# A change to a kernel

A Trainium2 kernel in Tile. Each change is traced through the code before it is run; then its result is given, and at the end why.

## The inputs

From the reference program:

~~~python
D_MODEL = 1024
BATCH = 1
SEQ = 2048
DEPTH = 1
DEC_BATCH = 8
DEC_SEQ = 16
PAST_LEN = 2048
CHUNK = 64
S5_GROUP = 16
S5_GROUPS = 32
S5_WIDTH = S5_GROUP * S5_GROUPS
S5_STATE = 64
LRU_WIDTH = D_MODEL
LRU_HEADS = 16
LRU_HEAD_DIM = LRU_WIDTH // LRU_HEADS
LRU_C = 8.0
CONV_W = 4
IN_COLS = 2 * S5_WIDTH + 2 * LRU_WIDTH + 2 * D_MODEL
EPS = 1e-6
DT_MIN = 1e-3
DT_MAX = 1e-1
kernel_name = 'hybrid_s5_rglru_stream_step'
~~~

The reference program's inputs, by name, type and shape:

~~~text
x_prompt: float32 [1, 2048, 1024]
x_sample: float32 [8, 16, 1024]
state_s5: float32 [1, 8, 32, 64, 2]
state_lru: float32 [1, 8, 1024]
state_conv: float32 [1, 8, 3, 1024]
ln_gain: float32 [1, 1024]
w_in: float32 [1, 1024, 5120]
s5_lambda_re: float32 [1, 32, 64]
s5_lambda_im: float32 [1, 32, 64]
s5_log_dt: float32 [1, 32]
s5_b_re: float32 [1, 32, 64, 16]
s5_b_im: float32 [1, 32, 64, 16]
s5_c_re: float32 [1, 32, 16, 64]
s5_c_im: float32 [1, 32, 16, 64]
s5_d: float32 [1, 32, 16]
w_glu: float32 [1, 512, 512]
b_glu: float32 [1, 512]
conv_w: float32 [1, 4, 1024]
conv_b: float32 [1, 1024]
lru_wa: float32 [1, 16, 64, 64]
lru_ba: float32 [1, 16, 64]
lru_wx: float32 [1, 16, 64, 64]
lru_bx: float32 [1, 16, 64]
lru_lambda: float32 [1, 1024]
w_pa: float32 [1, 512, 1024]
w_pb: float32 [1, 1024, 1024]
w_out: float32 [1, 1024, 1024]
final_gain: float32 [1024]
~~~

## The kernel

This version passes the check below. Parts that the changes do not touch are left out, as marked.

~~~python
import math
from contextlib import ExitStack
import numpy as np
import concourse.bass as bass
from concourse import mybir
F32 = mybir.dt.float32
F16 = mybir.dt.float16
I32 = mybir.dt.int32
AF = mybir.ActivationFunctionType
ALU = mybir.AluOpType
MUL, ADD, SUB, MAX, MIN = ALU.mult, ALU.add, ALU.subtract, ALU.max, ALU.min
PSUM = bass.MemoryType.PSUM
DRAM = bass.MemoryType.DRAM
P = 128
D = 1024
KB = D // P
SEQ = 2048
NS, SS = 8, 16
# ... lines 19 to 25 stand in the diff
C_UA, C_ZA, C_UB, C_ZB, C_GA, C_GB = 0, 512, 1024, 2048, 3072, 4096
WS = 2.0 ** 8
YS = 2.0 ** 4
LS = 2.0 ** -5
US = 2.0 ** 6
WBS = 2.0 ** 12
VS = 2.0 ** 8
WCS = 2.0 ** 8
# ... lines 34 to 36 left out
def build(tc, I, O):
    nc = tc.nc
    V, S, G, PE, SP = nc.vector, nc.scalar, nc.gpsimd, nc.tensor, nc.sync
    def tt(out, a, b, op):
        V.tensor_tensor(out=out, in0=a, in1=b, op=op)
    def stt(out, a, s, b, op0, op1):
        V.scalar_tensor_tensor(out=out, in0=a, scalar=s, in1=b, op0=op0, op1=op1)
    def ts(out, a, s1, s2=None, op0=MUL, op1=None):
        if op1 is None:
            V.tensor_scalar(out=out, in0=a, scalar1=s1, scalar2=None, op0=op0)
        else:
            V.tensor_scalar(out=out, in0=a, scalar1=s1, scalar2=s2, op0=op0, op1=op1)
    def act(out, a, f, **kw):
# ... lines 50 to 57 stand in the diff
        cp = es.enter_context(tc.tile_pool(name="cp", bufs=1))
        wp = es.enter_context(tc.tile_pool(name="wp", bufs=1))
        def ps(tag, shape=(P, 512)):
            bufs = {"mm": 4, "a": 2, "b": 2}[tag]
            return psp.tile(list(shape), F32, tag=tag, name="ps_" + tag, bufs=bufs)
# ... lines 63 to 67 left out
        SP.dma_start(out=ident, in_=I["c_ident"])
        sgn = cp.tile([P, 1], F32, name="sgn")
        hpi = cp.tile([P, 1], F32, name="hpi")
        V.memset(hpi, math.pi / 2)
# ... lines 72 to 78 left out
        uD = dr.tile([512 * 8, 544], F16, name="uD")
        parD = dr.tile([16, P, NPAR], F32, name="parD")
        kpD = dr.tile([16, 2, 16, 2, 384], F16, name="kpD")
# ... lines 82 to 84 left out
        w_in = I["w_in"][0]
        def wcol(ap, c, nk):
            return ap[:, c:c + P].rearrange("(k p) c -> p k c", p=P)[:, 0:nk]
        def wsplit(dst, raw, nk):
            scopy(dst[:, 0:nk, 0], raw[:, 0:nk], WS)
            stt(dst[:, 0:nk, 1], raw[:, 0:nk], WS, dst[:, 0:nk, 0], MUL, SUB)
        class Stream:
            def __init__(self, jobs):
                self.jobs, self.raw, self.sp, self.nl, self.ns = jobs, {}, {}, 0, 0
            def load(self):
                if self.nl < len(self.jobs):
                    src, nk = self.jobs[self.nl]
                    r = wp.tile([P, KB, P], F32, tag="wraw", name="wraw", bufs=2)
                    SP.dma_start(out=r[:, 0:nk], in_=src)
                    self.raw[self.nl] = r
                    self.nl += 1
            def split(self):
                if self.ns < len(self.jobs):
                    w = wp.tile([P, KB, 2, P], F16, tag="wsp", name="wsp", bufs=3)
# ... lines 104 to 116 stand in the diff
            V.reciprocal(out=r, in_=r)
            ts(ss, ss, 1.0 / D, EPS, MUL, ADD)
            tt(t, r, r, MUL)
            tt(t, t, ss, MUL)
            ts(t, t, -0.5, 1.5, MUL, ADD)
            tt(r, r, t, MUL)
        hT = []
        def gemm(p, W, rhs, nk):
            for k in range(nk):
                xh, xl = rhs(k)
                PE.matmul(p, lhsT=W[:, k, 0], rhs=xh, start=(k == 0), stop=False)
                PE.matmul(p, lhsT=W[:, k, 0], rhs=xl, start=False, stop=False)
                PE.matmul(p, lhsT=W[:, k, 1], rhs=xh, start=False, stop=(k == nk - 1))
        def proj(W, n, tag="mm"):
            w = TILES[n][1]
            p = ps(tag)[:, :w]
            gemm(p, W, lambda k: (hT[n][:, k, 0], hT[n][:, k, 1]), KB)
            return p
        def transp(out, in_):
            k = in_.shape[0]
            PE.matmul(out, lhsT=in_, rhs=ident[0:k, 0:k], start=True, stop=True, is_transpose=True)
        hctx = ExitStack()
        hp = hctx.enter_context(tc.tile_pool(name="hp", bufs=1))
        for n, (t0, w) in enumerate(TILES):
            hT.append(hp.tile([P, KB, 2, w], F16, name=f"hT{n}"))
        jobs = []
        for b in range(8):
            jobs.append((wcol(w_in, C_UB + P * b, KB), KB))
            jobs.append((wcol(w_in, C_ZB + P * b, KB), KB))
        for m in range(8):
            jobs.append((wcol(w_in, C_GB + P * m, KB), KB))
            jobs.append((wcol(I["w_pb"][0], P * m, KB), KB))
        for j in [("z", 0), ("z", 1), ("g", 0), ("z", 2), ("g", 1), ("z", 3), ("g", 2), ("g", 3)]:
            if j[0] == "z":
                jobs.append((wcol(w_in, C_ZA + P * j[1], KB), KB))
            else:
                jobs.append((wcol(I["w_glu"][0], P * j[1], 4), 4))
        pa_order = [("g", 0), ("p", 0), ("g", 1), ("p", 1), ("g", 2), ("p", 2), ("g", 3), ("p", 3),
                    ("g", 4), ("p", 4), ("g", 5), ("g", 6), ("g", 7), ("p", 5), ("p", 6), ("p", 7)]
        for j in pa_order:
            if j[0] == "g":
                jobs.append((wcol(w_in, C_GA + P * j[1], KB), KB))
            else:
                jobs.append((wcol(I["w_pa"][0], P * j[1], 4), 4))
        ws = Stream(jobs)
        x_p, x_s = I["x_prompt"][0], I["x_sample"].rearrange("b t d -> (b t) d")
        def xrows(t0):
            return x_p[t0:t0 + P] if t0 < SEQ else x_s[t0 - SEQ:t0 - SEQ + P]
        with ExitStack() as p1x:
            p1 = p1x.enter_context(tc.tile_pool(name="p1", bufs=1))
            xts = {}
            def load_x(n):
                t0, w = TILES[n]
                for i in range(w // P):
                    xt = p1.tile([P, D], F32, tag="xt", name="xt", bufs=4)
                    SP.dma_start(out=xt, in_=xrows(t0 + P * i))
                    xts[n, i] = xt
            rowg = p1.tile([8, P], F32, name="rowg")
            SP.dma_start(out=rowg, in_=I["ln_gain"][0].rearrange("(b c) -> b c", c=P))
# ... lines 176 to 178 left out
            for m in range(2):
                r = wp.tile([P, KB, P], F32, tag="wraw", name="wraw", bufs=2)
                SP.dma_start(out=r, in_=wcol(w_in, C_UA + P * m, KB))
                wraws.append(r)
            SP.dma_start(out=sgn, in_=I["c_sgn"])
            rows = p1.tile([68, P], F32, name="rows")
            for r0, r1, src in ((32, 40, I["conv_b"][0]), (56, 64, I["lru_lambda"][0]), (64, 68, I["b_glu"][0])):
                SP.dma_start(out=rows[r0:r1], in_=src.rearrange("(b c) -> b c", c=P))
            SP.dma_start(out=rows[0:32], in_=I["conv_w"][0].rearrange("k (b c) -> (k b) c", c=P))
            SP.dma_start(out=rows[40:48], in_=I["lru_ba"][0].rearrange("(b h) c -> b (h c)", h=2))
            SP.dma_start(out=rows[48:56], in_=I["lru_bx"][0].rearrange("(b h) c -> b (h c)", h=2))
# ... lines 190 to 214 stand in the diff
                    pt = ps("ab"[k % 2])[:, :w]
                    for i in range(w // P):
                        transp(pt[:, P * i:P * i + P], xts[n, i][:, P * k:P * k + P])
                    act(hT[n][:, k, 0], pt, AF.Copy, scale=ln_c[:, k:k + 1])
                    stt(hT[n][:, k, 1], pt, ln_c[:, k:k + 1], hT[n][:, k, 0], MUL, SUB)
            uE = [p1.tile([P, 8, 2, 2, NC], F16, name=f"uE{m}") for m in range(4)]
            def evac_ua(m, n, p):
                t0, w = TILES[n]
                c0, c1 = t0 // Q, (t0 + w) // Q
                pv = p.rearrange("p (c j t) -> p j t c", j=2, t=8)
                for j in range(2):
                    scopy(uE[m][:, :, 0, j, c0:c1], pv[:, j], US / WS)
                for j in range(2):
                    stt(uE[m][:, :, 1, j, c0:c1], pv[:, j], US / WS, uE[m][:, :, 0, j, c0:c1], MUL, SUB)
            def params():
                pp = ps("a")
                transp(pp[:, 0:68], rows)
                V.tensor_copy(out=PC[:, 8:76], in_=pp[:, 0:68])
                ts(HB, PC[:, 48:68], 0.5)
                ts(HB[:, 16:20], bg_c, 0.5)
                sp_t = p1.tile([P, 6, 8], F32, name="sp_t")
# ... lines 236 to 241 stand in the diff
                tt(z2, zz, zz, MUL)
                V.memset(acc, 1.0 / 19)
                for k in range(8, -1, -1):
                    tt(acc, acc, z2, MUL)
                    ts(acc, acc, 1.0 / (2 * k + 1), op0=ADD)
                tt(acc, acc, zz, MUL)
                ts(t8, lam_c, -1.0, 0.0, MUL, MAX)
                stt(acc, acc, 2.0, t8, MUL, ADD)
# ... lines 250 to 259 stand in the diff
                ld = p1.tile([48, 2], F32, name="ld")
                SP.dma_start(out=ld[32:48], in_=I["s5_log_dt"][0].rearrange("(q g) -> q g", g=2))
                V.tensor_copy(out=R3[32:48].rearrange("q (g p) -> q g p", g=2),
                              in_=ld[32:48, :, None].to_broadcast([16, 2, 64]))
                bst = p1.tile([P, 32, 16], F32, name="bst")
                bsw = p1.tile([P, 32, 16], F32, name="bsw")
                bre, bim = (I[k][0].rearrange("g p h -> p g h") for k in ("s5_b_re", "s5_b_im"))
                SP.dma_start(out=bst[0:64], in_=bre)
                SP.dma_start(out=bst[64:128], in_=bim)
                SP.dma_start(out=bsw[0:64], in_=bim)
                SP.dma_start(out=bsw[64:128], in_=bre)
                cn = p1.tile([P, 2, 4, 2, 64], F32, name="cn")
                cre, cim = (I[k][0].rearrange("(a g) h p -> (g h) a p", a=4) for k in ("s5_c_re", "s5_c_im"))
                SP.dma_start(out=cn[:, 0, :, 0], in_=cre)
                SP.dma_start(out=cn[:, 0, :, 1], in_=cim)
                SP.dma_start(out=cn[:, 1, :, 0], in_=cim)
                SP.dma_start(out=cn[:, 1, :, 1], in_=cre)
                yield
                pp = ps("a")
                transp(pp[:, 0:48], R3)
                SQ = p1.tile([P, 48, 16], F32, name="SQ")
                free = list(range(48))
                def nt(k=1):
# ... lines 283 to 285 left out
                pr3 = nt(3)
# ... lines 287 to 289 left out
                def pexp(out, x):
                    n, r, a = nt(), nt(), nt()
                    ts(x, x, -87.0, 88.0, MAX, MIN)
                    ts(n, x, 1.0 / math.log(2.0), MAGIC, MUL, ADD)
                    ts(n, n, -MAGIC, op0=ADD)
                    stt(r, n, -0.693359375, x, MUL, ADD)
                    stt(r, n, 2.12194440e-4, r, MUL, ADD)
                    V.memset(a, 1.0 / 5040)
                    for f in (720, 120, 24, 6, 2, 1, 1):
                        tt(a, a, r, MUL)
                        ts(a, a, 1.0 / f, op0=ADD)
                    ts(n, n, 127.0, 8388608.0, ADD, MUL)
                    V.tensor_copy(out=r.bitcast(I32), in_=n)
                    tt(out, a, r, MUL)
                dt_ = nt()
                tmp = nt()
# ... lines 306 to 311 stand in the diff
                yield
                ang2 = nt(2)
                kq = nt(2)
                tt(ang2[:, 0], lim, dt_, MUL)
                def reduce_(a, k):
                    ts(k, a, 0.5 / math.pi, MAGIC, MUL, ADD)
                    ts(k, k, -MAGIC, op0=ADD)
                    for c in (6.28125, 1.93405151367e-3, 1.25566021e-6):
                        stt(a, k, -c, a, MUL, ADD)
                reduce_(ang2[:, 0], kq[:, 0])
                ts(ang2[:, 1], ang2[:, 0], 16.0)
                reduce_(ang2[:, 1], kq[:, 1])
                ts(ang2, ang2, 3.1415925, -3.1415925, MIN, MAX)
                sn, cs = nt(2), nt(2)
# ... lines 326 to 331 stand in the diff
                tt(lr, mag, cs[:, 0], MUL)
                tt(li, mag, sn[:, 0], MUL)
                den, nr, t1_, t2_ = nt(), nt(), nt(), nt()
                tt(t1_, lre, lre, MUL)
# ... lines 336 to 338 left out
                ts(nr, lr, -1.0, op0=ADD)
# ... lines 340 to 345 left out
                tt(ci, t1_, t2_, SUB)
                tt(ci, ci, den, MUL)
                yield
                m16 = nt()
# ... lines 350 to 354 left out
                stk = p1.tile([P, 4, 16, 2], F32, name="stk")
# ... lines 356 to 359 left out
                pw = p1.tile([P, 2, 32, 17], F32, name="pw")
                V.memset(pw[:, 0, :, 0:1], 1.0)
                V.memset(pw[:, 1, :, 0:1], 0.0)
                e2 = p1.tile([P, 2, 16, 64], F32, name="e2")
                ef = e2.rearrange("p r q c -> p (r q c)")
                pwt = ef[:, 0:512].rearrange("p (r g e) -> p r g e", r=2, g=32)
                V.tensor_copy(out=pw[:, :, :, 1], in_=stk[:, 0:2])
                def cmul(o_r, o_i, ar, ai, br, bi, t1, t2):
                    tt(t1, ar, br, MUL)
                    tt(t2, ai, bi, MUL)
                    tt(o_r, t1, t2, SUB)
                    tt(t1, ar, bi, MUL)
                    tt(t2, ai, br, MUL)
                    tt(o_i, t1, t2, ADD)
                yield
                k = 1
                while k < 16:
                    br, bi = (pw[:, r, :, k:k + 1].to_broadcast([P, 32, k]) for r in range(2))
                    cmul(pw[:, 0, :, k + 1:2 * k + 1], pw[:, 1, :, k + 1:2 * k + 1],
                         pw[:, 0, :, 1:k + 1], pw[:, 1, :, 1:k + 1], br, bi, pwt[:, 0, :, 0:k], pwt[:, 1, :, 0:k])
                    k *= 2
                    yield
                yield
                ts(bsw[0:64], bsw[0:64], -1.0)
# ... lines 384 to 390 left out
                tt(bsw, bt[:, 2], bt[:, 3], SUB)
                yield
                cc = p1.tile([P, 2, 512], F32, name="cc")
                for i in range(2):
                    pp = ps("a")
                    for a in range(4):
                        transp(pp[:, P * a:P * a + P], cn[:, i, a].rearrange("p r x -> p (r x)"))
                    ts(cc[:, i], pp, sgn if i == 0 else -1.0)
                yield
                et = p1.tile([P, 2, 16, P], F32, name="et")
                un = nt(2)
                t1_ = nt()
# ... lines 403 to 405 left out
                ts(t1_, t1_, -0.5, 1.5, MUL, ADD)
                V.memset(et[:, 0, :, 0:1], 1.0)
                V.memset(et[:, 1, :, 0:1], 0.0)
                tt(et[:, 0, :, 1], cs[:, 1], t1_, MUL)
                tt(et[:, 1, :, 1], sn[:, 1], t1_, MUL)
                k = 1
# ... lines 412 to 419 stand in the diff
                pv = parD.rearrange("q p x -> p q x")
                G.dma_start(out=pv[:, :, O_PR:O_PR + 34], in_=pw[:, 0].rearrange("p (q g) e -> p q (g e)", g=2))
                G.dma_start(out=pv[:, :, O_PI:O_PI + 34], in_=pw[:, 1].rearrange("p (q g) e -> p q (g e)", g=2))
                for o, src in ((O_B, bst), (O_BS, bsw)):
                    G.dma_start(out=pv[:, :, o:o + 32], in_=src.rearrange("p (q g) h -> p q (g h)", g=2))
                for o, src in ((O_C, cc[:, 0]), (O_CS, cc[:, 1])):
                    G.dma_start(out=pv[:, :, o:o + 32], in_=src.rearrange("p (q x) -> p q x", x=32))
                G.dma_start(out=pv[:, :, O_ER:O_ER + P], in_=et[:, 0])
                G.dma_start(out=pv[:, :, O_EI:O_EI + P], in_=et[:, 1])
                m16c = p1.tile([P, 16], F32, name="m16c")
                V.tensor_copy(out=m16c, in_=m16)
                G.dma_start(out=pv[:, :, O_M], in_=m16c)
            prep = params()
            def split_ua(m):
                w = p1.tile([P, KB, 2, P], F16, name=f"wua{m}")
                wsplit(w, wraws[m], KB)
                wua.append(w)
                if m < 2:
# ... lines 438 to 467 stand in the diff
            for _ in prep:
                pass
        gctx = ExitStack()
        gp = gctx.enter_context(tc.tile_pool(name="gp", bufs=1, side="right", reuse_waits="tile"))
        NSMALL = 17
        slots = 51
        def gt(shape, dt=F32, name="g"):
            return gp.tile(list(shape), dt, tag="g", name=name, bufs=slots)
        def wt(n, dt=F32, name="g", extra=()):
            w = TILES[n][1]
            if n == NT - 1:
                return gp.tile([P] + list(extra) + [w], dt, tag="s", name=name, bufs=NSMALL)
            return gt([P] + list(extra) + [w], dt, name)
# ... lines 481 to 486 left out
        SP.dma_start(out=rows2, in_=I["state_lru"][0].rearrange("s (b c) -> (s b) c", c=P))
        rows3 = [gt([96, P], F32, name=f"rows3{i}") for i in range(2)]
        cst = I["state_conv"][0].rearrange("s k (b c) -> (s k b) c", c=P)
        for i in range(2):
            SP.dma_start(out=rows3[i], in_=cst[96 * i:96 * i + 96])
        def lru_states():
            pp = ps("b")
# ... lines 494 to 496 left out
            ts(lrs[:, 0:64], pp[:, 0:64], LS)
# ... lines 498 to 503 left out
        def load_bd(b):
            r = wbd[b % 2]
            for i, k in enumerate(("lru_wa", "lru_wx")):
                for h in range(2):
                    SP.dma_start(out=r[64 * h:64 * h + 64, i, 64 * h:64 * h + 64], in_=I[k][0, 2 * b + h])
        def split_bd(b):
            w = gt([P, 2, 2, P], F16, name="wbs")
# ... lines 511 to 515 left out
        st = {}
        def conv_tile(b, n, p):
            t0, w = TILES[n]
            cw = [PC[:, 8 + 8 * k + b:9 + 8 * k + b] for k in range(4)]
            cb = PC[:, 40 + b:41 + b]
            xc = wt(n, name="xc")
            if n < NT - 1:
                ub = gt([P, 3 + w], name="ub")
                if n == 0:
                    V.memset(ub[:, 0:3], 0.0)
                else:
                    V.tensor_copy(out=ub[:, 0:3], in_=st["ub"][:, w:w + 3])
                scopy(ub[:, 3:], p, 1.0 / WS)
                st["ub"] = ub
                if n == NT - 2:
                    V.tensor_copy(out=CT[:, 0, :, b], in_=ub[:, w:w + 3])
                src = [ub[:, k:k + w] for k in range(4)]
                xo = xc
            else:
                ub = gt([P, NS, 3 + SS], name="ub")
                V.tensor_copy(out=ub[:, :, 0:3], in_=CS[:, :, :, b])
                scopy(ub[:, :, 3:], p.rearrange("p (s t) -> p s t", s=NS), 1.0 / WS)
                V.tensor_copy(out=CT[:, 1:, :, b], in_=ub[:, :, SS:SS + 3])
                src = [ub[:, :, k:k + SS] for k in range(4)]
                xo = xc.rearrange("p (s t) -> p s t", s=NS)
# ... lines 541 to 550 stand in the diff
            out = []
            for i, tag in enumerate("ab"):
                p = ps(tag)[:, :w]
# ... lines 554 to 566 stand in the diff
            stt(q, a, 1.0, q, ADD, MUL)
            st[b, n] = (a, pt, q)
        def root_tile(b, n):
            pt = st[b, n][1]
            act(pt, pt, AF.Sqrt, scale=(0.5 * LS) ** 2)
        def scan_tile(b, n):
            a, pt, q = st[b, n]
            if n < NT - 1:
                w = TILES[n][1]
                tt(q, q, pt, MUL)
                prev = st.get(("h", b, n - 1))
                V.tensor_tensor_scan(out=q, data0=a, data1=q, initial=0.0 if n == 0 else prev[:, w - 1:w],
                                     op0=MUL, op1=ADD)
                if n == NT - 2:
                    ts(LL[:, 0, b:b + 1], q[:, w - 1:w], 1.0 / LS)
                st["h", b, n] = q
            else:
                ax, gx = gt([P, NS, SS + 1], name="ax"), gt([P, NS, SS + 1], name="gx")
                V.memset(ax[:, :, 0:1], 0.0)
                scopy(ax[:, :, 1:], a.rearrange("p (s t) -> p s t", s=NS))
                V.tensor_copy(out=gx[:, :, 0], in_=H0[:, :, b])
                tt(gx[:, :, 1:], q.rearrange("p (s t) -> p s t", s=NS), pt.rearrange("p (s t) -> p s t", s=NS), MUL)
# ... lines 589 to 591 left out
                ts(LL[:, 1:, b], gx[:, :, SS], 1.0 / LS)
                st["h", b, n] = gx
        def silu_tile(b, n, p):
            sz = wt(n, name="sz")
            act(sz, p, AF.Tanh, scale=0.5 / WS)
            stt(sz, sz, 1.0, p, ADD, MUL)
            st["z", b, n] = sz
        def y_tile(b, n):
            h, sz = st.pop(("h", b, n)), st.pop(("z", b, n))
            if n < NT - 1:
# ... lines 602 to 604 left out
                tt(szv, h[:, :, 1:], szv, MUL)
            y = wt(n, F16, "y", (2,))
            scopy(y[:, 0], sz)
            tt(y[:, 1], sz, y[:, 0], SUB)
            Y[b, n] = y
# ... lines 610 to 642 stand in the diff
        h0n, dn, e16 = sm[:, 0:256], sm[0:16, 256:320], sm[0:64, 320:336]
        dT = sm[0:64, 336:352]
        kadd = gt([64, 16, 16], name="kadd")
        V.memset(dn, 0.0)
        s5d = I["s5_d"][0].rearrange("(q g) h -> q g h", g=2)
        SP.dma_start(out=dn[:, 0:16], in_=s5d[:, 0])
        SP.dma_start(out=dn[:, 48:64], in_=s5d[:, 1])
        SP.dma_start(out=h0n, in_=I["state_s5"][0].rearrange("s (q g) p r -> (s q) (g p r)", g=2))
        SP.dma_start(out=e16, in_=I["c_e16"])
        def s5_init(_):
            pp = ps("b")
# ... lines 654 to 657 left out
            ts(h0s, pp[:, 0:256].rearrange("p (r s q) -> p r q s", r=2, s=NS), VS)
# ... lines 659 to 661 left out
        def s5_load(q):
            par = gt([P, NPAR], name="par")
            SP.dma_start(out=par, in_=parD[q])
            u = gt([P, 2, 2, 2, NC], F16, name="u")
            SP.dma_start(out=u.rearrange("p g l j c -> p g (l j c)"),
                     in_=uD[256 * q:256 * q + 256].rearrange("(g p) x -> p g x", g=2))
            sv[q] = {"par": par, "u": u}
        def s5_mats(q):
# ... lines 670 to 676 left out
            for nm, pr_, pi_, m1, m2 in (("wb", O_PR, O_PI, O_B, O_BS), ("wc", O_PR, O_PI, O_C, O_CS)):
                w_, t = gt([P, 2, 2, 16, 8], name=nm), gt([P, 2, 2, 16, 8], name="t")
                for dst, po, mo in ((w_, pr_, m1), (t, pi_, m2)):
# ... lines 680 to 734 left out
        def s5_pe2(q):
# ... lines 736 to 742 left out
            for g in range(2):
                for r in range(2):
                    src, dst = p[64 * r:64 * r + 64, g], v[64 * g:64 * g + 64, r]
# ... lines 746 to 769 left out
            for g in range(2):
                for r in range(2):
                    dst, src = hst[64 * r:64 * r + 64, g], hh[64 * g:64 * g + 64, :, r]
# ... lines 773 to 777 left out
        def s5_pe3(q):
# ... lines 779 to 781 left out
            for g in range(2):
# ... lines 783 to 794 left out
                sc = 1.0 / (VS * WCS)
# ... lines 796 to 816 left out
        def out_states():
# ... lines 818 to 828 left out
            G.dma_start(out=O["lru_s"][0].rearrange("s (b c) -> (s b) c", c=P), in_=so[8:72, 0])
            cpv = O["conv_p"][0].rearrange("s k (b c) -> (s k b) c", c=P)
            csv = O["conv_s"][0].rearrange("s k (b c) -> (s k b) c", c=P)
            G.dma_start(out=cpv, in_=so[0:24, 1])
            G.dma_start(out=csv[0:104], in_=so[24:128, 1])
            G.dma_start(out=csv[104:192], in_=so[0:88, 2])
        def out_states2():
# ... lines 836 to 839 left out
            tt(a[:, 0], a[:, 0], b2[:, 0], SUB)
# ... lines 841 to 847 left out
        def out_states3(so2):
            pl = ps("b")
# ... lines 850 to 853 left out
            for r in range(2):
                ts(o1[:, :, r], pl[:, P * r:P * r + P], 1.0 / VS)
                ts(o2[:, :, r], pl[0:16, 256 + P * r:384 + P * r], 1.0 / VS)
            G.dma_start(out=O["s5_s"][0].rearrange("s (q g) p r -> (s q) (g p r)", g=2), in_=o1.rearrange("p x r -> p (x r)"))
            G.dma_start(out=O["s5_p"][0, 0].rearrange("(q g) p r -> q (g p r)", g=2), in_=o2.rearrange("p x r -> p (x r)"))
        for v in sorted(x for x in visits if x < 0):
            for f, q in visits.pop(v):
                f(q)
        vi = 0
        def visit():
            nonlocal vi
# ... lines 865 to 873 stand in the diff
                g = wt(n, name="gb")
# ... lines 875 to 880 stand in the diff
                G.dma_start(out=mbD[m, :, t0:t0 + w], in_=g)
                if n < NT - 1:
# ... lines 883 to 888 stand in the diff
                t = gt([P, 8, 2, 32], name="ya")
                SP.dma_start(out=t.rearrange("p t j c -> p (t j c)"),
                             in_=yDp[n, 1024 * m:1024 * m + 1024].rearrange("(p t) x -> p (t x)", t=8))
            else:
                t = gp.tile([P, 8, 2, 8], F32, tag="s", name="ya", bufs=NSMALL)
                SP.dma_start(out=t.rearrange("p t j c -> p (t j c)"),
# ... lines 895 to 897 left out
        def ya_split(m, n):
            ya = ya_load(m, n)
            t = wt(n, F16, "yh", (2,))
            tv = [t[:, l].rearrange("p (c j t) -> p j t c", j=2, t=8) for l in range(2)]
            yv = ya.rearrange("p t j c -> p j t c")
            for j in range(2):
                scopy(tv[0][:, j], yv[:, j])
            for j in range(2):
                tt(tv[1][:, j], yv[:, j], tv[0][:, j], SUB)
# ... lines 907 to 909 left out
        def za_tile(m, n, p):
            t = wt(n, name="qz")
            act(t, p, AF.Tanh, scale=0.5 / WS)
            stt(t, t, 1.0, p, ADD, MUL)
            qz[m, n] = t
        yA = {}
        def glu_tile(m, n, p, ya):
            g = wt(n, name="gl")
            act(g, p, AF.Tanh, scale=0.5 / WS, bias=HB[:, 16 + m:17 + m])
            gv = g.rearrange("p (c j t) -> p j t c", j=2, t=8)
            yv = ya.rearrange("p t j c -> p j t c")
            for j in range(2):
                stt(gv[:, j], gv[:, j], 1.0, yv[:, j], ADD, MUL)
            z = qz.pop((m, n))
            stt(z, z, YS / (4.0 * WS), g, MUL, MUL)
            y = wt(n, F16, "yA", (2,))
            scopy(y[:, 0], z)
            tt(y[:, 1], z, y[:, 0], SUB)
            yA[m, n] = y
        ji = 32
        for kind, m in [("z", 0), ("z", 1), ("g", 0), ("z", 2), ("g", 1), ("z", 3), ("g", 2), ("g", 3)]:
            W = ws.take(ji)
            ji += 1
            for n in range(NT):
                w = TILES[n][1]
                if kind == "z":
                    p = proj(W, n)
                    if m < 2:
                        for mm in (2 * m, 2 * m + 1):
                            ya_split(mm, n)
                    za_tile(m, n, p)
                else:
                    ya = ya_load(m, n)
# ... lines 943 to 948 stand in the diff
                out_states3(so2)
        M = {}
        tg = {}
        mbt = {}
        order = [(m, n) for kind, m in pa_order if kind == "p" for n in range(NT)]
        nmb = 0
        def mb_load():
            nonlocal nmb
            if nmb < len(order):
                m, n = order[nmb]
                t0, w = TILES[n]
                t = wt(n, name="mb")
                SP.dma_start(out=t, in_=mbD[m, :, t0:t0 + w])
# ... lines 962 to 967 stand in the diff
            if (kind, m) == ("p", 5):
# ... lines 969 to 981 stand in the diff
                    p = proj(W, n)
                    g = wt(n, name="ga")
                    act(g, p, AF.Tanh, scale=0.5 / WS)
                    tg[m, n] = g
                else:
                    mb_load()
                    p = ps("mm")[:, :w]
                    gemm(p, W, lambda k: (yA[k, n][:, 0], yA[k, n][:, 1]), 4)
                    g, mb = tg.pop((m, n)), mbt.pop((m, n))
                    stt(g, g, 1.0, p, ADD, MUL)
                    tt(g, g, mb, ADD)
                    y = wt(n, F16, "m", (2,))
                    sc = YS / (2.0 * YS * WS)
# ... lines 995 to 1000 stand in the diff
        def xload(t0):
            xt = wop.tile([P, D], F32, tag="xo", name="xo", bufs=4)
            SP.dma_start(out=xt, in_=xrows(t0))
            return xt
        tl = [(n, i) for n in range(NT) for i in range(TILES[n][1] // P)]
        xo = {j: xload(TILES[n][0] + P * i) for j, (n, i) in enumerate(tl[:2])}
        for j, (n, i) in enumerate(tl):
            t0 = TILES[n][0] + P * i
            if j + 2 < len(tl):
# ... lines 1010 to 1034 stand in the diff
        ("conv_p", (1, 1, 3, D)), ("s5_s", (1, NS, 32, 64, 2)), ("lru_s", (1, NS, D)), ("conv_s", (1, NS, 3, D))]
def consts():
    sg = np.ones((P, 1), np.float32)
    sg[64:] = -1.0
    e = np.zeros((64, 16), np.float32)
    for p in list(range(16)) + list(range(48, 64)):
        e[p, p % 16] = 1.0
    return {"c_ident": np.eye(P, dtype=np.float32), "c_sgn": sg, "c_e16": e}
def kernel(**inputs):
    import concourse.bacc as bacc
    import concourse.tile as tile
    from concourse.bass_utils import run_bass_kernel_spmd
    arrays = {k: np.ascontiguousarray(v) for k, v in inputs.items()}
    arrays.update(consts())
    nc = bacc.Bacc("TRN2", target_bir_lowering=False, num_devices=1)
    ins = {k: nc.dram_tensor(k, a.shape, mybir.dt.from_np(a.dtype), kind="ExternalInput").ap()
# ... lines 1051 to 1057 stand in the diff
~~~

## The check

Each version is built for the chip and then run in the instruction-level simulator with its race detector on. The run must end, and the outputs must be finite and agree with the reference within bounds. A version can fail by a data race, a semaphore race, a deadlock, NaN or inf, wrong values, a read of memory that it has not written, or a refusal by the build. The simulator fills memory that was never written with NaN and refuses most reads of bytes that still belong to an earlier tile. Tile gives a tile its slot at its first write; tiles of one tag take their slots in the order in which the code first writes them, while other ready work may be reordered; a deadlock over slots is found when the kernel is built.

## Change 1, to the kernel above

~~~diff
--- before.py
+++ after.py
@@ -19,7 +19,6 @@
 T = SEQ + NS * SS
 TILES = [(0, 512), (512, 512), (1024, 512), (1536, 512), (2048, 128)]
 NT = len(TILES)
-ENGINES = {mybir.EngineType.PE, mybir.EngineType.SP, mybir.EngineType.Pool}
 Q = 16
 NC = T // Q
 EPS = 1e-6
@@ -50,8 +49,6 @@
         S.activation(out=out, in_=a, func=f, **kw)
     def scopy(out, a, scale=1.0):
         act(out, a, AF.Copy, scale=scale)
-    bctx = ExitStack()
-    bctx.enter_context(tc.manual_schedule(engines={mybir.EngineType.Activation}))
     with ExitStack() as es:
         psp = es.enter_context(tc.tile_pool(name="psp", bufs=1, space=PSUM))
         dr = es.enter_context(tc.tile_pool(name="dr", bufs=1, space=DRAM))
@@ -104,13 +101,15 @@
                     wsplit(w, self.raw.pop(self.ns), self.jobs[self.ns][1])
                     self.sp[self.ns] = w
                     self.ns += 1
-            def take(self, i):
-                while self.ns < min(i + 2, len(self.jobs)):
-                    while self.nl < min(self.ns + 2, len(self.jobs)):
-                        self.load()
-                    self.split()
+            def step(self):
                 while self.nl < min(self.ns + 2, len(self.jobs)):
                     self.load()
+                self.split()
+                while self.nl < min(self.ns + 2, len(self.jobs)):
+                    self.load()
+            def take(self, i):
+                while self.ns <= i:
+                    self.step()
                 return self.sp.pop(i)
         def rstd(r, ss, t):
             act(r, ss, AF.Sqrt, scale=1.0 / D, bias=epsb)
@@ -190,25 +189,20 @@
             pp = ps("a")
             transp(pp[:, 0:8], rowg)
             V.tensor_copy(out=ln_c, in_=pp[:, 0:8])
-            def norm_tile(n, each=False):
-                t0, w = TILES[n]
-                nt = w // P
-                st = p1.tile([P, 12], F32, tag="st", name="st", bufs=2)
-                for i in range(nt):
-                    jk = p1.tile([P, D], F16, tag="jk", name="jk", bufs=1)
-                    act(jk, xts[n, i], AF.Square, accum_out=st[:, i:i + 1])
-                    if each:
-                        rstd(st[:, 4 + i:5 + i], st[:, i:i + 1], st[:, 8 + i:9 + i])
-                        ts(xts[n, i], xts[n, i], st[:, 4 + i:5 + i])
-                if each:
-                    return
+            def norm_sums(n, i, st):
+                jk = p1.tile([P, D], F16, tag="jk", name="jk", bufs=1)
+                act(jk, xts[n, i], AF.Square, accum_out=st[:, i:i + 1])
+            def norm_scale(n, st):
+                nt = TILES[n][1] // P
                 rstd(st[:, 4:4 + nt], st[:, 0:nt], st[:, 8:8 + nt])
                 for i in range(nt):
                     xt = xts[n, i]
                     if i % 2:
+                        act(xt, xt, AF.Copy, scale=st[:, 4 + i:5 + i])
+                    else:
                         ts(xt, xt, st[:, 4 + i:5 + i])
-                    else:
-                        act(xt, xt, AF.Copy, scale=st[:, 4 + i:5 + i])
+            def stats():
+                return p1.tile([P, 12], F32, tag="st", name="st", bufs=2)
             def trans_tile(n, ks=range(KB)):
                 t0, w = TILES[n]
                 for k in ks:
@@ -236,6 +230,7 @@
                 al, ee, zz, z2, acc, t8 = (sp_t[:, i] for i in range(6))
                 stt(al, lam_c, -1.0, lam_c, MUL, MAX)
                 act(ee, al, AF.Exp, scale=-1.0)
+                yield
                 ts(t8, ee, 2.0, op0=ADD)
                 V.reciprocal(out=t8, in_=t8)
                 tt(zz, ee, t8, MUL)
@@ -250,10 +245,6 @@
                 ts(SPL[:, 0], acc, 2.0)
                 ts(SPL[:, 1], acc, -4.0)
                 yield
-                zt = p1.tile([P, 8, P], F16, name="zt")
-                V.memset(zt, 0.0)
-                G.dma_start(out=kpD.rearrange("q g h l x -> (q g h l) x")[:, 0:P].rearrange("(a r) x -> a r x", r=8),
-                            in_=zt)
                 R3 = p1.tile([48, P], F32, name="R3")
                 SP.dma_start(out=R3[0:16], in_=I["s5_lambda_re"][0].rearrange("(q g) p -> q (g p)", g=2))
                 SP.dma_start(out=R3[16:32], in_=I["s5_lambda_im"][0].rearrange("(q g) p -> q (g p)", g=2))
@@ -306,6 +297,10 @@
                 V.tensor_copy(out=tmp, in_=ldt)
                 pexp(dt_, tmp)
                 yield
+                zt = p1.tile([P, 8, P], F16, name="zt")
+                V.memset(zt, 0.0)
+                G.dma_start(out=kpD.rearrange("q g h l x -> (q g h l) x")[:, 0:P].rearrange("(a r) x -> a r x", r=8),
+                            in_=zt)
                 mag = nt()
                 tt(tmp, lre, dt_, MUL)
                 pexp(mag, tmp)
@@ -326,6 +321,7 @@
                 act(sn, ang2, AF.Sin)
                 stt(kq, ang2, -1.0, ang2, MUL, MAX)
                 act(cs, kq, AF.Sin, scale=-1.0, bias=hpi)
+                yield
                 yield
                 prm = nt(4)
                 lr, li, cr, ci = (prm[:, i] for i in range(4))
@@ -412,8 +408,16 @@
                 while k < 127:
                     w = min(k, 127 - k)
                     br, bi = (et[:, r, :, k:k + 1].to_broadcast([P, 16, w]) for r in range(2))
-                    cmul(et[:, 0, :, k + 1:k + w + 1], et[:, 1, :, k + 1:k + w + 1],
-                         et[:, 0, :, 1:w + 1], et[:, 1, :, 1:w + 1], br, bi, e2[:, 0, :, 0:w], e2[:, 1, :, 0:w])
+                    ar, ai = et[:, 0, :, 1:w + 1], et[:, 1, :, 1:w + 1]
+                    t1, t2 = e2[:, 0, :, 0:w], e2[:, 1, :, 0:w]
+                    tt(t1, ar, br, MUL)
+                    tt(t2, ai, bi, MUL)
+                    tt(et[:, 0, :, k + 1:k + w + 1], t1, t2, SUB)
+                    if k > 32:
+                        yield
+                    tt(t1, ar, bi, MUL)
+                    tt(t2, ai, br, MUL)
+                    tt(et[:, 1, :, k + 1:k + w + 1], t1, t2, ADD)
                     k *= 2
                     yield
                 yield
@@ -438,30 +442,37 @@
                     r = wp.tile([P, KB, P], F32, tag="wraw", name="wraw", bufs=2)
                     SP.dma_start(out=r, in_=wcol(w_in, C_UA + P * (m + 2), KB))
                     wraws.append(r)
-            norm_tile(0, True)
+            st = stats()
+            for i in range(4):
+                norm_sums(0, i, st)
+                rstd(st[:, 4 + i:5 + i], st[:, i:i + 1], st[:, 8 + i:9 + i])
+                ts(xts[0, i], xts[0, i], st[:, 4 + i:5 + i])
             split_ua(0)
             trans_tile(0)
             for n in range(NT):
-                if n + 1 < NT:
+                more = n + 1 < NT
+                if more:
                     load_x(n + 1)
                 for m in range(4):
                     p = proj(wua[m], n)
+                    evac_ua(m, n, p)
                     if n == 0 and m < 3:
                         split_ua(m + 1)
-                    evac_ua(m, n, p)
-                    if n + 1 < NT:
+                    if more:
                         if m == 0:
-                            norm_tile(n + 1)
-                        if m >= 1:
-                            trans_tile(n + 1, ((0, 1), (2, 3, 4), (5, 6, 7))[m - 1])
-                    if n >= 1 or m == 3:
+                            st = stats()
+                            for i in range(TILES[n + 1][1] // P):
+                                norm_sums(n + 1, i, st)
+                        if m == 1:
+                            norm_scale(n + 1, st)
+                        if m >= 2:
+                            trans_tile(n + 1, range(4 * m - 8, 4 * m - 4))
+                    if n or m:
                         next(prep, None)
-                        if n >= 2:
+                        if n > 1 and m in (0, 3):
                             next(prep, None)
-                    if n == 3 and m >= 2:
-                        ws.load()
-                        if m == 3:
-                            ws.split()
+                    if n == 3 and m == 2:
+                        ws.step()
             for m in range(4):
                 G.dma_start(out=uD[1024 * m:1024 * m + 1024].rearrange("(p t) x -> p (t x)", t=8),
                             in_=uE[m].rearrange("p t l j c -> p (t l j c)"))
@@ -541,10 +552,11 @@
             ts(xo, src[0], cw[0], cb, MUL, ADD)
             for k in range(1, 4):
                 stt(xo, src[k], cw[k], xo, MUL, ADD)
-            xs = wt(n, F16, "xs", (2,))
+            st[b, n] = (xc, wt(n, F16, "xs", (2,)))
+        def conv_split(b, n):
+            xc, xs = st[b, n]
             scopy(xs[:, 0], xc)
             tt(xs[:, 1], xc, xs[:, 0], SUB)
-            st[b, n] = (xc, xs)
         def gates_pe(b, n):
             w = TILES[n][1]
             xc, xs = st[b, n]
@@ -554,13 +566,17 @@
                 gemm(p, wbs[b][:, i:i + 1], lambda k: (xs[:, 0], xs[:, 1]), 1)
                 out.append(p)
             return out
-        def gates_post(b, n, pr, pi):
-            xc, xs = st[b, n]
-            c = slice(b, b + 1)
-            pt, q, a = wt(n, name="pt"), wt(n, name="q"), wt(n, name="a")
+        def gates_a(b, n, pr, pi):
+            xc = st[b, n][0]
+            pt, q = wt(n, name="pt"), wt(n, name="q")
             act(pt, pr, AF.Tanh, scale=0.5 / WS, bias=HB[:, b:b + 1])
             act(q, pi, AF.Tanh, scale=0.5 / WS, bias=HB[:, 8 + b:9 + b])
             ts(pt, pt, 1.0, 0.0, ADD, MAX)
+            st[b, n] = (xc, pt, q)
+        def gates_b(b, n):
+            xc, pt, q = st[b, n]
+            c = slice(b, b + 1)
+            a = wt(n, name="a")
             act(a, pt, AF.Exp, scale=SPL[:, 1, c])
             act(pt, pt, AF.Tanh, scale=SPL[:, 0, c])
             stt(q, q, 1.0, xc, ADD, MUL)
@@ -610,33 +626,41 @@
         for b in range(8):
             W = ws.take(2 * b)
             for n in range(NT):
-                conv_tile(b, n, proj(W, n))
-                if b == 0 and n == 2:
+                p = proj(W, n)
+                g = gates_pe(b, n - 2) if n >= 2 else None
+                conv_tile(b, n, p)
+                if g:
+                    gates_a(b, n - 2, *g)
+                conv_split(b, n)
+                if g:
+                    gates_b(b, n - 2)
+                if b == 0 and n == 1:
                     lru_states()
-                if n >= 2:
-                    gates_post(b, n - 2, *gates_pe(b, n - 2))
-            W = ws.take(2 * b + 1)
+                if n == 0:
+                    ws.step()
             if b + 1 < 8:
                 split_bd(b + 1)
                 if b + 2 < 8:
                     load_bd(b + 2)
+            W = ws.take(2 * b + 1)
             for n in range(2):
                 p = proj(W, n)
                 g = gates_pe(b, n + 3)
                 silu_tile(b, n, p)
-                gates_post(b, n + 3, *g)
+                gates_a(b, n + 3, *g)
+                gates_b(b, n + 3)
             for n in range(NT):
                 root_tile(b, n)
             p = proj(W, 2)
             for n in range(NT):
                 scan_tile(b, n)
             silu_tile(b, 2, p)
+            ws.step()
             for n in range(3):
                 y_tile(b, n)
             for n in range(3, NT):
                 silu_tile(b, n, proj(W, n))
                 y_tile(b, n)
-        bctx.close()
         hv = gt([P, 2, 2, 16, NS], name="hv")
         h0s, vss = hv[:, 0], hv[:, 1]
         sm = gt([P, 544], name="sm")
@@ -865,9 +889,8 @@
             for f, q in visits.pop(vi, ()):
                 f(q)
             vi += 1
+        W, W2 = ws.take(16), ws.take(17)
         for m in range(8):
-            W = ws.take(16 + 2 * m)
-            W2 = ws.take(17 + 2 * m)
             for n in range(NT):
                 t0, w = TILES[n]
                 p = proj(W, n)
@@ -875,6 +898,8 @@
                 act(g, p, AF.Tanh, scale=0.5 / WS)
                 if n < NT - 1:
                     visit()
+                if n == 2:
+                    ws.step()
                 p = ps("mm")[:, :w]
                 gemm(p, W2, lambda k: (Y[k, n][:, 0], Y[k, n][:, 1]), KB)
                 stt(g, g, 1.0, p, ADD, MUL)
@@ -883,6 +908,8 @@
                     visit()
             if m == 0:
                 out_states()
+            if m < 7:
+                W, W2 = ws.take(18 + 2 * m), ws.take(19 + 2 * m)
         assert not visits, visits
         def ya_load(m, n):
             if n < NT - 1:
@@ -943,6 +970,8 @@
                     p = ps("mm")[:, :w]
                     gemm(p, W, lambda k: (yh[k, n][:, 0], yh[k, n][:, 1]), 4)
                     glu_tile(m, n, p, ya)
+                if n == 1:
+                    ws.step()
             if (kind, m) == ("z", 0):
                 so2 = out_states2()
             elif (kind, m) == ("z", 1):
@@ -962,6 +991,14 @@
                 mbt[m, n] = t
                 nmb += 1
         mb_load()
+        wks = []
+        def split_wo(k):
+            r = wop.tile([P, D], F32, tag="wor", name="wor", bufs=2)
+            SP.dma_start(out=r, in_=I["w_out"][0, P * k:P * k + P])
+            for h in range(2):
+                c = slice(512 * h, 512 * h + 512)
+                scopy(wo[:, k, 0, c], r[:, c], WS)
+                stt(wo[:, k, 1, c], r[:, c], WS, wo[:, k, 0, c], MUL, SUB)
         for kind, m in pa_order:
             W = ws.take(ji)
             ji += 1
@@ -969,13 +1006,7 @@
                 hctx.close()
                 wop = hctx.enter_context(tc.tile_pool(name="wop", bufs=1))
                 wo = wop.tile([P, KB, 2, D], F16, name="wo")
-                for k in range(KB):
-                    r = wp.tile([P, D], F32, tag="wraw", name="wraw", bufs=2)
-                    SP.dma_start(out=r, in_=I["w_out"][0, P * k:P * k + P])
-                    for h in range(2):
-                        scopy(wo[:, k, 0, 512 * h:512 * h + 512], r[:, 512 * h:512 * h + 512], WS)
-                        stt(wo[:, k, 1, 512 * h:512 * h + 512], r[:, 512 * h:512 * h + 512], WS,
-                            wo[:, k, 0, 512 * h:512 * h + 512], MUL, SUB)
+                wks = list(range(KB))
             for n in range(NT):
                 w = TILES[n][1]
                 if kind == "g":
@@ -995,6 +1026,10 @@
                     scopy(y[:, 0], g, sc)
                     stt(y[:, 1], g, sc, y[:, 0], MUL, SUB)
                     M[m, n] = y
+                if n == 1:
+                    ws.step()
+                if wks:
+                    split_wo(wks.pop(0))
         gain = wop.tile([P, D], F32, name="gain")
         SP.dma_start(out=gain, in_=I["final_gain"][None, :].to_broadcast([P, D]))
         sc = 1.0 / (YS * WS)
@@ -1010,25 +1045,29 @@
                 xo[j + 2] = xload(TILES[tl[j + 2][0]][0] + P * tl[j + 2][1])
             x = xo.pop(j)
             st_ = cp.tile([P, 4], F32, tag="st2", name="st2", bufs=3)
-            for h in range(2):
-                p = ps("mm")
-                for k in range(KB):
-                    lh = [M[k, n][:, l, P * i:P * i + P] for l in range(2)]
-                    PE.matmul(p, lhsT=lh[0], rhs=wo[:, k, 0, 512 * h:512 * h + 512], start=(k == 0), stop=False)
-                    PE.matmul(p, lhsT=lh[0], rhs=wo[:, k, 1, 512 * h:512 * h + 512], start=False, stop=False)
-                    PE.matmul(p, lhsT=lh[1], rhs=wo[:, k, 0, 512 * h:512 * h + 512], start=False, stop=(k == KB - 1))
-                xh = x[:, 512 * h:512 * h + 512]
-                stt(xh, p, sc, xh, MUL, ADD)
-                jk = wop.tile([P, 512], F16, tag="jk2", name="jk2", bufs=2)
-                act(jk, xh, AF.Square, accum_out=st_[:, h:h + 1])
-            tt(st_[:, 0:1], st_[:, 0:1], st_[:, 1:2], ADD)
-            rstd(st_[:, 3:4], st_[:, 0:1], st_[:, 2:3])
-            stt(x, x, st_[:, 3:4], gain, MUL, MUL)
             if t0 < SEQ:
                 dst = O["y_prompt"][0, t0:t0 + P]
             else:
                 dst = O["y_sample"].rearrange("b t d -> (b t) d")
-            G.dma_start(out=dst, in_=x)
+            for h in range(2):
+                c = slice(512 * h, 512 * h + 512)
+                p = ps("mm")
+                for k in range(KB):
+                    lh = [M[k, n][:, l, P * i:P * i + P] for l in range(2)]
+                    PE.matmul(p, lhsT=lh[0], rhs=wo[:, k, 0, c], start=(k == 0), stop=False)
+                    PE.matmul(p, lhsT=lh[0], rhs=wo[:, k, 1, c], start=False, stop=False)
+                    PE.matmul(p, lhsT=lh[1], rhs=wo[:, k, 0, c], start=False, stop=(k == KB - 1))
+                stt(x[:, c], p, sc, x[:, c], MUL, ADD)
+                jk = wop.tile([P, 512], F16, tag="jk2", name="jk2", bufs=2)
+                act(jk, x[:, c], AF.Square, accum_out=st_[:, h:h + 1])
+                tt(x[:, c], x[:, c], gain[:, c], MUL)
+            tt(st_[:, 0:1], st_[:, 0:1], st_[:, 1:2], ADD)
+            rstd(st_[:, 3:4], st_[:, 0:1], st_[:, 2:3])
+            act(x[:, 0:512], x[:, 0:512], AF.Copy, scale=st_[:, 3:4])
+            ts(x[:, 512:], x[:, 512:], st_[:, 3:4])
+            for h in range(2):
+                c = slice(512 * h, 512 * h + 512)
+                G.dma_start(out=dst[:, c], in_=x[:, c])
         gctx.close()
         hctx.close()
 OUTS = [("y_prompt", (1, SEQ, D)), ("y_sample", (NS, SS, D)), ("s5_p", (1, 1, 32, 64, 2)), ("lru_p", (1, 1, D)),
@@ -1051,7 +1090,7 @@
            for k, a in arrays.items()}
     outs = {k: nc.dram_tensor("o_" + k, s, F32, kind="ExternalOutput").ap() for k, s in OUTS}
     with tile.TileContext(nc) as tc:
-        with tc.manual_schedule(engines=ENGINES):
+        with tc.manual_schedule():
             build(tc, ins, outs)
     r = run_bass_kernel_spmd(nc, [arrays], core_ids=[0])
     return tuple(r.results[0]["o_" + k] for k, _ in OUTS)
~~~

### Trace

1. Hunks in order.
- `ENGINES` and `bctx` go; `tc.manual_schedule()` is called without an engine list.
- `Stream.take` is rebuilt around `step` (tags `wraw` 2, `wsp` 3).
- `norm_tile` becomes `norm_sums`, `norm_scale` and `stats` (tag `st` 2, `jk` 1).
- `params` gains yields, moves `zt`, and opens `cmul` in the last table loop.
- The UA loop is re-ordered.
- `conv_tile` loses its split; `gates_post` becomes `gates_a` and `gates_b`.
- The b, m, z/g and pa loops call `ws.step()`.
- `w_out` staging moves to tag `wor` in `wop`.
- The final norm multiplies gain per half and stores halves.

2. Stream, first trips. In the UA loop at n=3, m=2, `step` loads jobs 0 and 1, splits 0, then loads 2 into the slot that split 0 has read. The four UA raws have left `wraw` by the end of n=0, since `split_ua(0)` runs before the loop and `split_ua(m + 1)` runs for m<3. `take(0)` sees ns=1. At b=0, n=0 a step splits 1, `take(1)` pops it, and the later step splits 2. Live `wsp`: at most two, of three.

3. Stream, middle. At b=7, job 15 is taken and step splits 16. `take(16), take(17)` splits 17: 15, 16, 17 fill three slots. At m=0, n=2, step splits 18 into the slot of 15, whose last `proj` came before. After the n loop `take(19)` splits 19 into the slot of 16, whose last `proj(W, 4)` is already written. Had this `take` stood inside the n loop, before `proj(W, 4)`, the order could lock; it does not.

4. Stream, last. m=6 ends with ns=32; m=7 splits 32 and takes nothing. From ji=32 each pass splits one ahead at n==1, up to 56 jobs (16+16+8+16). `split` and `load` both guard the end, and the last `take(55)` finds ns=56. No key is missing from `sp`.

5. Norm. Tile 0: sums, `rstd` and scale per block, as before. For n+1: m=0 sums, m=1 `norm_scale`, m=2 gives `range(0, 4)`, m=3 gives `range(4, 8)`. All 8 k of `hT[n+1]` are written before `proj(..., n+1)`. Tile 4 has one block, so columns 0, 4, 8 only. `load_x(n+1)` reuses four `xt` slots after `trans_tile(n)`, already written in the code. The dictionary `st = {}` replaces the tile name only after the UA loop.

6. Does any yield in `params` expose a shared temporary? `e2` serves `t1, t2` across the new yield at k=64, w=63; the code that runs between touches `hT`, `uE` and weights, not `e2`. Columns 65:128 of both parts are written from 1:64 and column 64. `zt` still precedes the shown end of `params`, and `for _ in prep: pass` drains the generator before p1 is left. Its kpD zeros stay ahead of phase s5.

7. Gates tuple. At n≥2 `gates_pe(b, n - 2)` reads `(xc, xs)`; `conv_split(b, n - 2)` wrote xs two trips earlier. `gates_a` stores `(xc, pt, q)`, and `gates_b` reads exactly three and stores `(a, pt, q)`, the form `root_tile` and `scan_tile` unpack. `xs` is not needed after the PE. For n=3, 4 the second loop calls a then b. The first read of every name has a writer.

8. `lru_states` moves from n=2 to n=1; its readers are `CS` at n=4 and `H0` in `scan_tile`, both later. `ps("b")` has two slots and no gate pair is open at n=1.

9. With every engine in program order, can a slot be wanted while its holder's last read lies further on? PSUM first: `mm` holds one p, plus `proj(W, 2)` over the scans, of 4; gates hold one `a` and one `b` of 2. That closes PSUM in the b loop.

10. Tag `g` (51) in the b loop at b=7: Y holds 28. Before the scans, a, pt, q for n<4 make 12 and sz makes 2, so 42; the xc and xs still waiting and one `wbs` give about 45. `ax` and `gx` come while earlier a and pt are freed. Tag `s` (17): 7 Y, plus xc, xs, pt, q, a, sz and y, make at most 14.

11. Tag `g` in the pa loop, the tightest printed place: before p5, M 20, yA 16, tg for g5 to g7 12, one prefetched mb: 49. `mb_load` in p5 makes 50. The new M tile is written after `tt(g, g, mb, ADD)`, which frees the current mb: 50 again. Next trip starts one tg lower and one M higher. 50 fits 51.

12. The m loop keeps 32 Y, leaving 19 for s5, the `gb` tiles and the rest. Most s5 bodies are left out, so this count cannot be formed; the diff changes no line of theirs, only ACT and DVE order. Both `visit()` calls stand where the preceding p has been read.

13. `w_out`. `wop` replaces `hp` after g7, the last `proj` on hT. hT bytes per partition: 8·2·2176·2 = 69632. `wop`: wo 32768, wor 8192, gain 4096, xo 16384, jk2 2048, sum 63488. It fits even the old hole. `wks` gives 5 splits in p5 and 3 in p6; all eight k are in `wo` before the output matmuls. `wor` has two slots, each read by its scopy and stt before the next load.

14. Final norm. Square reads `x[:, c]` before the gain multiply writes it; a cross-engine WAR on a tracked tile. `st_` columns 0 and 1 are both filled before their add. Half 0 is scaled on ACT, half 1 on DVE, with a [P, 1] scale, giving x·r·gain as before. Two stores cover columns 0:1024. The `xo` reuse waits for both.

15. Operands: `AF.Copy` with a [P, 1] scale already occurred in the norm. The Trainium skill page "PSUM — Partial Sum Buffer" says GpSimd cannot touch PSUM; the new lines give GpSimd only DMAs from SBUF. The call without an engine list rests on a default not printed; nothing shown speaks against it.

16. Weighing: no fault found. The riskiest new access is the `wsp` reuse by `take(19 + 2 * m)`, closed by its place after the n loop; next is tag `g` in p5, closed at 50 of 51. The remaining doubt is a slot deadlock in the unprinted s5 visits under full program order. The forecast is a pass.

Verdict before the run: it passes the check (chance of passing: 86 in 100).

### Result

The version passed the check.

## Why change 1 passed

A near version deadlocked:

~~~text
DeadlockException: Deadlock detected!
Tile wraw_12423 (needed by I-12424, InstDMACopy from kernel.py::997) is waiting for a slot of tag 'wraw' (without tag= or offset=, a tile's tag is its name) of pool 'wp' (bufs=2); all of that tag's slots are held by wraw_12175, wraw_12315.
If the tiles on a line above must be live at the same time, raise bufs= for their tag or give some of them another tag.
  line 1092, in kernel: with tile.TileContext(nc) as tc:
~~~

From that version to this one:

~~~diff
--- before.py
+++ after.py
@@ -994,5 +994,5 @@
         wks = []
         def split_wo(k):
-            r = wp.tile([P, D], F32, tag="wraw", name="wraw", bufs=2)
+            r = wop.tile([P, D], F32, tag="wor", name="wor", bufs=2)
             SP.dma_start(out=r, in_=I["w_out"][0, P * k:P * k + P])
             for h in range(2):
~~~

The place most easily broken is the `w_out` staging. The stream stays two loads ahead: `while self.nl < min(self.ns + 2, len(self.jobs))`. At `("p", 5)`, `ji` is 53. The `if n == 1` step of the previous pass left `ns` at 54 and `nl` at 56, so raws 54 and 55 hold both `wraw` slots. `take(53)` splits nothing.

At n=0 `split_wo(wks.pop(0))` comes next, while raw 54 is split only by `ws.step()` at n=1. With staging in `wraw`, the DMA waits for that split. The split's `scopy` is written behind the staging `scopy` on ScalarE, which `tc.manual_schedule()` keeps in code order, and that one waits for the DMA. The cycle closes.

The near version's message fits: `InstDMACopy`, tag `wraw`, `bufs=2`, two holders. They are likely raws 54 and 55, and the waiter likely `split_wo(0)`; the message names no jobs. The rule comes from the code and the message.

`r = wop.tile([P, D], F32, tag="wor", name="wor", bufs=2)` breaks the cycle: each `wor` slot is freed by its own `scopy` and `stt`. In the starting kernel `take(53)` drove `ns` to 55, leaving one raw pending and one `wraw` slot free.

On a chip. No chip run of this version is shown, and a pass in the simulator leaves that open.

The trace in hindsight. The forecast was right. Step 13 decided it: `wor` has its own two slots, read before reuse, all eight k are filled, and `wop` sums to 63488 bytes. It never asked why the tag left `wraw`. Step 4 had the needed state ("each pass splits one ahead") but did not count the two raws pending at `ji` 53. Step 16 ranked the `wsp` reuse first and so passed over this place. Step 3's remark about `take` inside the loop is not run; step 10's "about 45" is an estimate. Step 12 rested on left-out s5 bodies and step 15 on an unprinted default; the pass settles the s5 slot doubt for the build and shows that the default call is accepted.

To carry over. When a prefetching stream changes how far it splits ahead and another loader may share its tag, count the raws pending where that loader first writes. Under manual order, check that the release of a slot is not written behind the loader's own consumers.
